# Transformer forward pass with mixed attention, retention, sparse attention and gated MLPs

A Trainium2 kernel in Tile, and a series of changes to it. Each change is traced through the code, then its result is given.

The kernel carries 256 tokens of width 1024 through its layers, with the residual kept in `self.x` in SBUF. `halves` loads a weight chunk into `raw` by DMA and splits each half of it into an F32R `whi` and `wlo` pair, and `mm3` sums three matmuls per product into one PSUM bank. `ws_chunk` computes a 256-feature chunk for all tokens at once, while `ws_chunks` computes several chunks in two passes of 128 tokens. `project_back` keeps four `accs` banks over all chunks of the contraction, holds the weights of the last three chunks, and then finishes the two token halves in turn. The framework derives all waits from the tile accesses and releases a slot when every access of its tile is done.

## The inputs

The reference program's inputs, by name, type and shape:

~~~text
x: float32 [1, 256, 1024]
mix_norm_g: float32 [1, 1024]
w_in: float32 [1, 1024, 8708]
b_forget: float32 [1, 4]
lambda_q1: float32 [1, 32]
lambda_k1: float32 [1, 32]
lambda_q2: float32 [1, 32]
lambda_k2: float32 [1, 32]
diff_norm_g: float32 [1, 64]
w_branch: float32 [1, 4, 256, 1024]
w_out: float32 [1, 1024, 1024]
mlp_norm_g: float32 [1, 1024]
w_up: float32 [1, 1024, 4096]
w_down: float32 [1, 4096, 1024]
final_norm_g: float32 [1024]
mix_norm_pre_2: float32 [2, 1024]
mix_norm_post_2: float32 [2, 1024]
ffn_norm_pre_2: float32 [2, 1024]
ffn_norm_post_2: float32 [2, 1024]
ffn_w_in_2: float32 [2, 1024, 5632]
ffn_w_out_2: float32 [2, 2816, 1024]
ret_w_in_2: float32 [1, 1024, 6144]
ret_w_out_2: float32 [1, 2048, 1024]
kv_norm_2: float32 [1024]
kv_w_2: float32 [1024, 1536]
cmp_pe_k_2: float32 [32, 64]
cmp_w1_k_2: float32 [2048, 256]
cmp_w2_k_2: float32 [256, 64]
cmp_pe_v_2: float32 [32, 64]
cmp_w1_v_2: float32 [2048, 256]
cmp_w2_v_2: float32 [256, 64]
nsa_w_in_2: float32 [1, 1024, 1072]
nsa_w_out_2: float32 [1, 1024, 1024]
rel_bias_2: float32 [32, 16]
~~~

## The kernel

This version passes the check below. Parts that the changes do not touch are left out, as marked.

~~~python
import math
from contextlib import ExitStack
import numpy as np
import concourse.bacc as bacc
import concourse.bass as bass
import concourse.tile as tile
from concourse import mybir
from concourse.bass_utils import run_bass_kernel_spmd
F32 = mybir.dt.float32
F32R = mybir.dt.float32r
BF = mybir.dt.bfloat16
AF = mybir.ActivationFunctionType
OP = mybir.AluOpType
AX = mybir.AxisListType
T = 256
D = 1024
KT = 8
EPS = 1e-6
NEG = -1e30
BIG = 1e30
FF = 4096
FFN = 2816
NFT = FFN // 128
SLOPES = [float(np.float32(2.0 ** (-8.0 * n / 16))) for n in range(1, 17)]
GAINS = ["mix_norm_g", "mlp_norm_g", "final_norm_g", "pre0", "post0", "fpre0", "fpost0", "kv", "pre1",
         "post1", "fpre1", "fpost1"]
NB = 386
def _ws(w):
    f = w.shape[1]
    return np.ascontiguousarray(
        w.reshape(KT, 128, f // 256, 2, 128).transpose(2, 1, 3, 0, 4).reshape(f // 256, 128, 2048))
def _as(w):
    k = w.shape[0]
    return np.ascontiguousarray(w.reshape(k // 256, 2, 128, 1024).transpose(0, 2, 1, 3).reshape(k // 256, 128, 2048))
def _an(w, n):
    f = w.shape[1]
    return np.ascontiguousarray(
        w.reshape(2, 4, 128, f // n, n).transpose(3, 0, 2, 1, 4).reshape(f // n * 2, 128, 4 * n))
# ... lines 39 to 47 left out
    def natural(m):
        return np.concatenate([m[:128, :128], m[128:, :]], 1)
    def keyed(m):
        return np.concatenate([m[:, :128].T, m[128:, 128:].T], 1)
# ... lines 52 to 79 left out
def _layout(p):
# ... lines 81 to 125 left out
    a["w_nq"] = _ws(q)
    g = w[:, 1024:].reshape(KT, 128, 16, 3).transpose(1, 0, 3, 2)
    a["w_ng"] = np.ascontiguousarray(g.reshape(128, KT * 48))
    a["w_no"] = _as(p["nsa_w_out_2"][0].reshape(2, 2, 4, 64, D).transpose(0, 2, 1, 3, 4).reshape(D, D))
    a["gains"] = np.stack([
# ... lines 131 to 138 left out
class Kernel:
    def __init__(self, nc, tc, I, out, dump=None):
        self.nc, self.tc, self.I, self.out = nc, tc, I, out
        self.dump = dump or (lambda *a: None)
        self.n_split = 0
    def pool(self, es, name, bufs=1, space=None):
        kw = {"space": space} if space else {}
        return es.enter_context(self.tc.tile_pool(name=name, bufs=bufs, **kw))
    def lo_engine(self):
        self.n_split += 1
        return self.nc.gpsimd if self.n_split % 2 else self.nc.vector
    def halves(self, name, i, width=2048):
        nc = self.nc
        raw = self.wraw.tile([128, 2048], F32, tag="raw", name="raw")
        nc.sync.dma_start(raw[:, :width], self.I[name][i])
        n = width // 2
        out = []
        for s in range(2):
            r = raw[:, s * n:(s + 1) * n]
            hi = self.wsp.tile([128, 1024], F32R, tag="whi", name="whi")
            lo = self.wsp.tile([128, 1024], F32R, tag="wlo", name="wlo")
            nc.scalar.activation(hi[:, :n], r, AF.Copy)
            self.lo_engine().tensor_tensor(lo[:, :n], r, hi[:, :n].bitcast(F32), op=OP.subtract)
            out.append((hi[:, :n], lo[:, :n]))
        return out
    def split(self, hi, lo, src, eng=None):
        self.nc.scalar.activation(hi, src, AF.Copy)
        (eng or self.nc.vector).tensor_tensor(lo, src, hi.bitcast(F32), op=OP.subtract)
    def mm3(self, out, lhs, rhs, start, stop):
        mm = self.nc.tensor.matmul
        mm(out, lhs[0], rhs[0], start=start, stop=False)
        mm(out, lhs[0], rhs[1], start=False, stop=False)
        mm(out, lhs[1], rhs[0], start=False, stop=stop)
    def ws_tile(self, out, half, x, nk=KT, c0=0):
        for k in range(nk):
            s = slice(c0 + k * 128, c0 + (k + 1) * 128)
            self.mm3(out, (half[0][:, s], half[1][:, s]), (x[0][:, k, :], x[1][:, k, :]), k == 0, k == nk - 1)
    def as_mm(self, out, x, k, w, start, stop, t):
        ts = slice(t * 128, (t + 1) * 128)
        self.mm3(out, (x[0][:, k, ts], x[1][:, k, ts]), w, start, stop)
    def bank(self):
        return self.ps.tile([128, 512], F32, tag="b", name="b")
    def bank2(self):
        return self.bank().rearrange("p (a t) -> p a t", a=2)
    def an_group(self, name, g, n, x):
        ps = [self.bank()[:, :n] for _ in range(2)]
        for c in range(2):
            for s, (hi, lo) in enumerate(self.halves(name, 2 * g + c, 4 * n)):
                for j in range(2):
                    k = c * 4 + s * 2 + j
                    w = (hi[:, j * n:(j + 1) * n], lo[:, j * n:(j + 1) * n])
                    for t in range(2):
                        self.as_mm(ps[t], x, k, w, k == 0, k == KT - 1, t)
        return ps
    def ws_chunk(self, name, i, x):
        ps = self.bank2()
        for j, half in enumerate(self.halves(name, i)):
            self.ws_tile(ps[:, j, :], half, x)
        return ps
    def ws_chunks(self, chunks, x):
        hs = [self.halves(name, i) for name, i in chunks]
        out = [self.bank2() for _ in chunks]
        for t in range(2):
            ts = slice(t * 128, (t + 1) * 128)
            xt = (x[0][:, :, ts], x[1][:, :, ts])
            for ps, h in zip(out, hs):
                for j in range(2):
                    self.ws_tile(ps[:, j, ts], h[j], xt)
        return out
    def as_t(self, acc, x, k, half, start, stop, t):
        for n in range(2):
            w = (half[0][:, n * 512:(n + 1) * 512], half[1][:, n * 512:(n + 1) * 512])
            self.as_mm(acc[n], x, k, w, start, stop, t)
    def project_back(self, name, nk, get, last, finish, before=None):
        accs = [[self.bank() for _ in range(2)] for _ in range(2)]
        n = nk // 2
        held = []
        for c in range(n):
            x, k0 = get(c)
            for s, half in enumerate(self.halves(name, c)):
                a = (x, k0 + s, half, c == 0 and s == 0, c == n - 1 and s == 1)
                if c < n - last:
                    for t in range(2):
                        self.as_t(accs[t], *a, t)
                else:
                    held.append(a)
        for t in range(2):
            for a in held:
                self.as_t(accs[t], *a, t)
            finish(t, accs[t])
    def gain(self, name):
        g = self.gp.tile([128, D], F32, tag="gain", name="gain")
        r = GAINS.index(name)
        self.nc.sync.dma_start(g, self.I["gains"][r:r + 1, :].to_broadcast([128, D]))
        return g
    def rstd(self, ss, n):
        nc, m = self.nc, ss.shape[1]
        ms = self.st.tile([128, m], F32, tag="ms", name="ms")
        nc.vector.tensor_scalar(ms, ss, 1.0 / n, EPS, op0=OP.mult, op1=OP.add)
        r = self.st.tile([128, m], F32, tag="rstd", name="rstd")
        nc.gpsimd.tensor_tensor(r, ms, self.mhalf[:, :m], op=OP.pow)
        return r
    def sumsq_rstd(self, halves, n):
        nc = self.nc
        ss = self.st.tile([128, 2], F32, tag="ss", name="ss")
        junk = self.jp.tile([128, 2, 512], BF, tag="junk", name="junk")
        nc.scalar.activation(junk[:, 0, :], halves[0], AF.Square, accum_out=ss[:, 0:1])
        if halves[1].space == bass.MemoryType.PSUM:
            nc.scalar.activation(junk[:, 1, :], halves[1], AF.Square, accum_out=ss[:, 1:2])
            nc.vector.tensor_scalar(ss[:, 0:1], ss[:, 0:1], n * EPS, None, op0=OP.add)
        else:
            nc.vector.tensor_tensor_reduce(junk[:, 1, :], halves[1], halves[1], 1.0, n * EPS, OP.mult, OP.add,
                                           ss[:, 1:2])
        ms = self.st.tile([128, 1], F32, tag="ms", name="ms")
        nc.vector.tensor_scalar(ms, ss[:, 0:1], ss[:, 1:2], 1.0 / n, op0=OP.add, op1=OP.mult)
        r = self.st.tile([128, 1], F32, tag="rstd", name="rstd")
        nc.gpsimd.tensor_tensor(r, ms, self.mhalf[:, :1], op=OP.pow)
        return r
    def new_x(self, pool=None, nk=KT):
        pool = pool or self.xp
        return (pool.tile([128, nk, T], F32R, tag="xh", name="xh"), pool.tile([128, nk, T], F32R, tag="xl", name="xl"))
    def transpose4(self, x, t, src, k0, rev=False):
        nc = self.nc
        ts = slice(t * 128, (t + 1) * 128)
        if rev:
            e = (1 - t) * 128
            ts = slice(e + 127, e - 1 if e else None, -1)
        ps = self.bank().rearrange("p (k t) -> p k t", k=4)
        for j in range(4):
            nc.tensor.transpose(ps[:, j, :], src[:, j * 128:(j + 1) * 128], self.ident)
        self.split(x[0][:, k0:k0 + 4, ts], x[1][:, k0:k0 + 4, ts], ps)
    def norm_t(self, t, outs):
        nc = self.nc
        src = [self.x[:, t, n * 512:(n + 1) * 512] for n in range(2)]
        r = self.sumsq_rstd(src, D)
        for g, x, rev in outs:
            xn = self.scr.tile([128, D], F32, tag="xn", name="xn")
            for n in range(2):
                s = slice(n * 512, (n + 1) * 512)
                nc.vector.scalar_tensor_tensor(xn[:, s], src[n], r, g[:, s], op0=OP.mult, op1=OP.mult)
                self.transpose4(x, t, xn[:, s], n * 4, rev)
    def post_t(self, t, acc, gain):
        nc = self.nc
        r = self.sumsq_rstd(acc, D)
        u = self.scr.tile([128, D], F32, tag="xn", name="xn")
        for n in range(2):
            s = slice(n * 512, (n + 1) * 512)
            nc.vector.scalar_tensor_tensor(u[:, s], acc[n], r, gain[:, s], op0=OP.mult, op1=OP.mult)
            (nc.vector if n else nc.gpsimd).tensor_tensor(self.x[:, t, s], u[:, s], self.x[:, t, s], op=OP.add)
    def run(self):
        nc, tc = self.nc, self.tc
        with ExitStack() as es:
# ... lines 291 to 301 left out
            self.x = self.rp.tile([128, 2, D], F32, name="res")
# ... lines 303 to 305 left out
            cm = self.cp.tile([128, 512], F32, name="cm")
            nc.sync.dma_start(cm, self.I["c_mat"])
            self.ident, self.uge, self.ule, self.ones = [cm[:, i * 128:(i + 1) * 128] for i in range(4)]
            self.mhalf = self.cp.tile([128, 8], F32, name="mhalf")
# ... lines 310 to 324 left out
    def pre(self, names, pools=(None,)):
        gains = [self.gain(n) for n in names]
        outs = []
        def norm(t):
            if not outs:
                outs.extend(self.new_x(p) for p in pools)
            self.norm_t(t, [(g, x, i == 0 and len(names) > 1) for i, (g, x) in enumerate(zip(gains, outs))])
        return norm, outs
    def block1_mix(self, xin):
        nc, I = self.nc, self.I
        with ExitStack() as es:
# ... lines 336 to 343 left out
            mk = cp.tile([128, 6, 384], BF, name="mk")
            nc.sync.dma_start(mk, I["c_mask"].rearrange("p (k c) -> p k c", k=6))
            cf = cp.tile([128, 4], F32, name="cf")
            nc.sync.dma_start(cf, I["c_fox"])
            sm = cp.tile([128, 196], F32, name="sm")
            nc.sync.dma_start(sm, I["small"].to_broadcast([128, 196]))
            v = cp.tile([128, 2, 4 * NB], F32, name="v")
# ... lines 351 to 354 left out
            def qk_load(i, qscale):
                t = qkp.tile([128, 2, 2, T], F32, tag="qk", name="qk")
                for s in range(2):
                    ps = self.ws_chunk("w_qk", 2 * i + s, xin)
                    if s == 0:
                        nc.scalar.activation(t[:, 0], ps, AF.Copy, scale=qscale)
                    else:
                        nc.vector.tensor_copy(t[:, 1], ps)
                return t
            y = [(yp.tile([128, 2, T], F32R, tag="yh", name="yh"), yp.tile([128, 2, T], F32R, tag="yl", name="yl"))
                 for _ in range(4)]
            mm = nc.tensor.matmul
            def av(pos, h, pt, vcol, first, last):
                rows = slice((h % 2) * 64, (h % 2) * 64 + 64)
                mm(pos[rows, 0:T], v[:, 0, vcol:vcol + 64], pt[:, 0:T], start=first, stop=False)
                mm(pos[rows, 128:T], v[:, 1, vcol:vcol + 64], pt[:, T:384], start=False, stop=last)
            qk = qk_load(0, 0.125)
            pos = None
            for h in range(4):
# ... lines 374 to 378 left out
                zes = sp.tile([128, 3, 384], F32, tag="s", name="s")
# ... lines 380 to 389 left out
                a = ptp.tile([128, 384], F32, tag="pt", name="pt")
# ... lines 391 to 397 left out
            def scores(q, k):
                ps = self.bank()
                mm(ps[:, 0:128], q[:, 0:128], k[:, 0:128], start=True, stop=True)
                mm(ps[:, 128:384], q[:, 128:T], k, start=True, stop=True)
                return ps
            SEG = (slice(0, 128), slice(128, 384))
            def masked_max(s, ps, bias, m):
                for t in range(2):
                    nc.vector.tensor_tensor_reduce(s[:, SEG[t]], ps[:, SEG[t]], bias[:, SEG[t]], 1.0, -3e38,
                                                   OP.add, OP.max, m[:, t:t + 1])
            def bias_of(kind, slope):
                b = bp.tile([128, 384], F32, tag="bias", name="bias")
                nc.gpsimd.tensor_scalar(b, mk[:, kind, :], -slope, None, op0=OP.mult)
                return b
            def transpose_p(p):
                ps = self.bank()
                for j in range(3):
                    nc.tensor.transpose(ps[:, j * 128:(j + 1) * 128], p[:, j * 128:(j + 1) * 128], self.ident)
                pt = ptp.tile([128, 384], F32, tag="pt", name="pt")
                nc.scalar.activation(pt, ps[:, :384], AF.Copy)
                return pt
            qks = [qk_load(1 + g, 0.125) for g in range(3)]
            for h in range(4):
                rows = slice((h % 2) * 64, (h % 2) * 64 + 64)
                s = sp.tile([128, 3, 384], F32, tag="s", name="s")
                m = self.st.tile([128, 3, 2], F32, tag="m3", name="m3")
# ... lines 424 to 426 left out
                nm = self.st.tile([128, 2], F32, tag="nm", name="nm")
                nc.vector.tensor_reduce(nm, m.rearrange("p g t -> p t g"), AX.X, OP.max, negate=True)
                z = self.st.tile([128, 2], F32, tag="z", name="z")
# ... lines 430 to 432 left out
                rz = self.st.tile([128, 2], F32, tag="rz", name="rz")
# ... lines 434 to 444 left out
            lam = self.st.tile([128, 4], F32, tag="lam", name="lam")
# ... lines 446 to 452 left out
            nlam = cp.tile([128, 1], F32, name="nlam")
            nc.vector.tensor_scalar(nlam, lam[:, 2:3], -linit, None, op0=OP.add)
            pd = self.bank().rearrange("p (t h d) -> p t h d", t=2, h=4)
            for h in range(4):
                bias = bias_of(0, SLOPES[4 + h])
                s = sp.tile([128, 3, 384], F32, tag="s", name="s")
                m = self.st.tile([128, 2, 2], F32, tag="m2", name="m2")
                z = self.st.tile([128, 4], F32, tag="z4", name="z4")
# ... lines 461 to 464 left out
                nm = self.st.tile([128, 4], F32, tag="nm4", name="nm4")
# ... lines 466 to 471 left out
                rz = self.st.tile([128, 4], F32, tag="rz4", name="rz4")
# ... lines 473 to 483 left out
            s = sp.tile([128, 3, 384], F32, tag="s", name="s").rearrange("p a c -> p (a c)")
# ... lines 485 to 487 left out
            ss = self.st.tile([128, 8], F32, tag="ss8", name="ss8")
# ... lines 489 to 502 left out
            f = self.st.tile([128, 2, 4], F32, tag="f", name="f")
            nc.vector.tensor_tensor(f, v[:, :, 1536:1540], sm[:, None, 128:132].to_broadcast([128, 2, 4]), op=OP.add)
            fe = self.st.tile([128, 2, 4], F32, tag="fe", name="fe")
# ... lines 506 to 508 left out
            lf = cp.tile([128, 2, 4, 32], F32, name="lf")
# ... lines 510 to 512 left out
            lf = lf.rearrange("p t h c -> p t (h c)")
            ps = self.bank()
            mm(ps[:, 0:128], lf[:, 0, :], self.ule, start=True, stop=True)
            mm(ps[:, 128:T], lf[:, 0, :], self.ones, start=True, stop=False)
            mm(ps[:, 128:T], lf[:, 1, :], self.ule, start=False, stop=True)
            ca = cp.tile([128, 2, T], F32, name="ca")
# ... lines 519 to 521 left out
            for h in range(4):
                rows = slice((h % 2) * 64, (h % 2) * 64 + 64)
                q, k = qk[rows, 0, h // 2, :], qk[rows, 1, h // 2, :]
                ps = self.bank()
                mm(ps[:, 0:128], q[:, 0:128], k[:, 0:128], start=True, stop=False)
                cr = slice(h * 32, h * 32 + 2)
                mm(ps[:, 0:128], ca[cr, 0, 0:128], ca[cr, 1, 0:128], start=False, stop=True)
                mm(ps[:, 128:384], q[:, 128:T], k, start=True, stop=False)
                mm(ps[:, 128:384], ca[cr, 0, 128:T], ca[cr, 1, :], start=False, stop=True)
                s = sp.tile([128, 3, 384], F32, tag="s", name="s")
                m = self.st.tile([128, 2], F32, tag="m1", name="m1")
                masked_max(s[:, 0, :], ps, mk[:, 4, :], m)
                nm = self.st.tile([128, 2], F32, tag="nm", name="nm")
                nc.vector.tensor_scalar(nm, m, -1.0, None, op0=OP.mult)
                z = self.st.tile([128, 2], F32, tag="z", name="z")
# ... lines 537 to 539 left out
                rz = self.st.tile([128, 2], F32, tag="rz", name="rz")
# ... lines 541 to 544 left out
                if h % 2 == 0:
                    pos = self.bank()[:, :T]
                av(pos, h, pt, 1024 + h * 64, True, True)
                if h % 2:
# ... lines 549 to 551 left out
            macc = mp.tile([128, KT, T], F32, name="macc")
            for i, n in enumerate((0, 1, 3, 2)):
                br = self.halves("w_branch", n)
                for d in range(4):
                    ps = self.ws_chunk("w_gate", n * 4 + d, xin)
                    g = gp.tile([128, 2, T], F32, tag="g", name="g")
                    nc.scalar.activation(g, ps, AF.Tanh, scale=0.5)
                    pb = self.bank2()
                    for j in range(2):
                        for k in range(2):
# ... lines 562 to 566 left out
                    if i == 0:
                        nc.vector.scalar_tensor_tensor(ms, g, 1.0, pb, op0=OP.add, op1=OP.mult)
                    else:
                        nc.vector.scalar_tensor_tensor(g, g, 1.0, pb, op0=OP.add, op1=OP.mult)
                        nc.gpsimd.tensor_tensor(ms, ms, g, op=OP.add)
            mx = self.new_x()
            for k in range(0, KT, 2):
                ms = macc[:, k:k + 2, :]
                nc.scalar.activation(mx[0][:, k:k + 2, :], ms, AF.Copy, scale=0.5)
# ... lines 576 to 578 left out
    def mix_out(self, mx, pool):
        nc = self.nc
        norm, nxt = self.pre(("mlp_norm_g",), (pool,))
        def finish(t, acc):
            for n in range(2):
                s = slice(n * 512, (n + 1) * 512)
                nc.vector.tensor_tensor(self.x[:, t, s], self.x[:, t, s], acc[n], op=OP.add)
            norm(t)
        self.project_back("w_out", KT, lambda c: (mx, 2 * c), 3, finish)
        return nxt[0]
    def mlp(self, xin):
        nc = self.nc
        gf = self.gain("final_norm_g")
        norm, nxt = self.pre(("pre0",))
        with ExitStack() as es:
            hp = self.pool(es, "mlp", 2)
            xh = self.pool(es, "mlph", 5)
            first = self.ws_chunks([("w_up", i) for i in range(3)], xin)
            def hidden(c):
                ps = first[c] if c < 3 else self.ws_chunk("w_up", c, xin)
                r = hp.tile([128, 2, T], F32, tag="r", name="r")
                nc.scalar.activation(r, ps, AF.Relu)
                s = hp.tile([128, 2, T], F32, tag="s", name="s")
                nc.vector.scalar_tensor_tensor(s, ps, 0.0, r, op0=OP.max, op1=OP.mult)
                h = self.new_x(xh, 2)
                self.split(h[0], h[1], s)
                return h
            def finish(t, acc):
                for n in range(2):
                    s = slice(n * 512, (n + 1) * 512)
                    nc.vector.tensor_tensor(self.x[:, t, s], self.x[:, t, s], acc[n], op=OP.add)
                src = [self.x[:, t, n * 512:(n + 1) * 512] for n in range(2)]
                r = self.sumsq_rstd(src, D)
                nc.vector.scalar_tensor_tensor(self.x[:, t, :], self.x[:, t, :], r, gf, op0=OP.mult, op1=OP.mult)
                norm(t)
            self.project_back("w_down", FF // 128, self.ahead(hidden, FF // 256), 3, finish)
        return nxt[0]
    def ahead(self, hidden, n):
        hs = {}
        def get(c):
            for i in range(c, n if c >= n - 4 else c + 2):
                if i not in hs:
                    hs[i] = hidden(i)
            return hs.pop(c), 0
        return get
    def retention(self, xin):
        nc, I = self.nc, self.I
        mm = nc.tensor.matmul
        with ExitStack() as es:
            cp = self.pool(es, "rc")
            tp = self.pool(es, "rt", 2)
            yp = self.pool(es, "ry", 4)
            cr = cp.tile([128, 4 * 384 + 4 * T], F32, name="cr")
            nc.sync.dma_start(cr, I["c_ret"])
            dm = cr[:, :1536].rearrange("p (h c) -> p h c", h=4)
            cs = cr[:, 1536:2048].rearrange("p (a t) -> p a t", a=2)
            sn = cr[:, 2048:].rearrange("p (a t) -> p a t", a=2)
            gpost = self.gain("post0")
            norm, nxt = self.pre(("fpre0",))
            first = self.ws_chunks([("w_rqk", i) for i in range(3)], xin)
            at = cp.tile([128, 4, 384], F32, name="at")
            for h in range(4):
                rot = []
                for s in range(2):
                    i = 2 * h + s
                    ps = first[i] if i < 3 else self.ws_chunk("w_rqk", i, xin)
                    a = tp.tile([128, 2, T], F32, tag=f"rot{s}", name="rot")
                    b = tp.tile([128, 2, T], F32, tag="rotb", name="rotb")
                    nc.vector.tensor_tensor(a, ps, cs, op=OP.mult)
                    for j in range(2):
                        nc.vector.tensor_tensor(b[:, j, :], ps[:, 1 - j, :], sn[:, j, :], op=OP.mult)
                    nc.gpsimd.tensor_tensor(a, a, b, op=OP.add)
                    rot.append(a)
                q, k = rot
                ps = self.bank()
                for j in range(2):
                    mm(ps[:, 0:T], k[:, j, 0:128], q[:, j, :], start=j == 0, stop=j == 1)
# ... lines 656 to 658 left out
            v = cp.tile([128, 2, 2048], F32, name="v")
            for g in range(4):
                ps = self.an_group("w_rv", g, 512, xin)
                for t in range(2):
                    nc.scalar.activation(v[:, t, g * 512:(g + 1) * 512], ps[t], AF.Copy)
            ys = []
            for g in range(4):
                ps = self.an_group("w_rg", g, 512, xin)
                sg = tp.tile([128, 2, 512], F32, tag="sg", name="sg", bufs=1)
                for t in range(2):
                    nc.scalar.activation(sg[:, t, :], ps[t], AF.Silu)
                vs = slice(g * 512, (g + 1) * 512)
                yx = self.new_x(yp, 4)
                ss = self.st.tile([128, 2], F32, tag="ss2", name="ss2")
                po = []
                for t in range(2):
                    p = self.bank()
                    mm(p, at[:, g, t * 128:t * 128 + 128], v[:, 0, vs], start=True, stop=t == 0)
                    if t:
                        mm(p, at[:, g, T:384], v[:, 1, vs], start=False, stop=True)
                    junk = self.jp.tile([128, 2, 512], BF, tag="junk", name="junk")
                    nc.scalar.activation(junk[:, 0, :], p, AF.Square, accum_out=ss[:, t:t + 1])
                    po.append(p)
                r = self.rstd(ss, 512)
                for t in range(2):
                    yn = tp.tile([128, 512], F32, tag="yn", name="yn")
                    nc.vector.scalar_tensor_tensor(yn, po[t], r[:, t:t + 1], sg[:, t, :], op0=OP.mult, op1=OP.mult)
                    self.transpose4(yx, t, yn, 0)
                ys.append(yx)
            def finish(t, acc):
                self.post_t(t, acc, gpost)
                norm(t)
            self.project_back("w_ro", 16, lambda c: (ys[c // 2], 2 * (c % 2)), 3, finish)
        return nxt[0]
    def ffn(self, xin, l, pre):
        nc = self.nc
        n = NFT // 2
        gpost = self.gain(f"fpost{l}")
        with ExitStack() as es:
            hp = self.pool(es, f"ffn{l}", 2)
            xh = self.pool(es, f"ffnh{l}", 5)
            first = self.ws_chunks([(f"w_fi{l}", i) for i in range(3)], xin)
            def hidden(c):
                ps = []
                for i in (2 * c, 2 * c + 1):
                    ps.append(first[i] if i < 3 else self.ws_chunk(f"w_fi{l}", i, xin))
                sg = hp.tile([128, 2, T], F32, tag="sg", name="sg")
                nc.scalar.activation(sg, ps[0], AF.Silu)
                s = hp.tile([128, 2, T], F32, tag="s", name="s")
                nc.vector.tensor_tensor(s, sg, ps[1], op=OP.mult)
                h = self.new_x(xh, 2)
                self.split(h[0], h[1], s)
                return h
            def finish(t, acc):
                self.post_t(t, acc, gpost)
                if pre:
                    pre[0](t)
                else:
                    for i in range(2):
                        s = slice(i * 512, (i + 1) * 512)
                        nc.sync.dma_start(self.out[t * 128:(t + 1) * 128, s], self.x[:, t, s])
            self.project_back(f"w_fo{l}", NFT, self.ahead(hidden, n), 3, finish)
        return pre and pre[1]
    def bias_rows(self):
        nc, I = self.nc, self.I
        dp = self.tc.dram_tile([16, 512], F32, name="rbrows")
        with ExitStack() as es:
            tp = self.pool(es, "tz")
            oh = tp.tile([32, 512], F32, name="oh")
            nc.sync.dma_start(oh, I["c_onehot"])
            rb = tp.tile([32, 16], F32, name="rb")
            nc.sync.dma_start(rb, I["rel"])
            ng = tp.tile([16, 512], F32, name="ng")
            nc.sync.dma_start(ng, I["c_negrow"])
            ps = self.bank()
            nc.tensor.matmul(ps[:16, :], rb, oh, start=True, stop=True)
            r = tp.tile([16, 512], F32, name="r")
# ... lines 736 to 738 left out
    def nsa(self, xkv, xq, xq_pool):
# ... lines 740 to 743 left out
        with ExitStack() as es:
# ... lines 745 to 747 left out
            tz = cp.tile([128, 16, T], F32, name="tz")
            rb = self.rbrows
            nc.sync.dma_start(tz, bass.AP(tensor=rb.tensor, offset=rb.offset + 128, ap=[[1, 128], [512, 16], [1, T]]))
            pe = tp.tile([128, 2, 16], F32, name="pe")
            nc.sync.dma_start(pe, I["c_pe"].rearrange("p (s m) -> p s m", s=2))
            w2 = tp.tile([128, 2, 2, 64], F32, name="w2")
            nc.sync.dma_start(w2, I["c_w2"].rearrange("p (s k c) -> p s k c", s=2, k=2))
            raw = tp.tile([128, KT * 48], F32, name="wng")
            nc.sync.dma_start(raw, I["w_ng"])
            wg = (tp.tile([128, KT, 48], F32R, name="wgh"), tp.tile([128, KT, 48], F32R, name="wgl"))
            self.split(wg[0], wg[1], raw.rearrange("p (k c) -> p k c", k=KT))
            kT = cp.tile([128, 2, 2, T], F32, name="kT")
            qT = cp.tile([128, 8, T], F32, name="qT")
            for b, ps in enumerate(self.ws_chunks([("w_kT", 0), ("w_kT", 1)], xkv)):
                nc.vector.tensor_copy(kT[:, b], ps)
            def queries(i):
                nc.scalar.activation(qT[:, 2 * i:2 * i + 2, :], self.ws_chunk("w_nq", i, xq), AF.Copy, scale=0.125)
            ps = self.an_group("w_kv", 1, 512, xkv)
            cd = tp.tile([128, 2, 8, 2, 64], F32, name="cd")
            for t in range(2):
                src = ps[t].rearrange("p (s d) -> p s d", s=8)
                nc.scalar.activation(cd[:, t, :, 0, :], src, AF.Copy)
                nc.vector.tensor_copy(cd[:, t, :, 1, :], src)
            queries(0)
            xc = []
            for s in range(2):
                xf = tp.tile([128, 16, 4, 15], F32, tag="xf", name="xf")
                for gp in range(2):
                    p = self.bank2()
                    for a in range(2):
                        for t in range(2):
                            nc.tensor.transpose(p[:, a, t * 128:(t + 1) * 128],
                                                cd[:, t, s * 4 + gp * 2 + a].rearrange("p u d -> p (u d)"), self.ident)
                    for a in range(2):
                        g = gp * 2 + a
                        for u in range(2):
                            rows = slice(u * 64, u * 64 + 64)
                            base = p[rows, a, u:u + 1]
                            src = bass.AP(tensor=base.tensor, offset=base.offset,
# ... lines 787 to 789 left out
                xs = (tp.tile([128, 16, 60], F32R, name=f"xch{s}"), tp.tile([128, 16, 60], F32R, name=f"xcl{s}"))
                self.split(xs[0], xs[1], xf.rearrange("p m g n -> p m (g n)"))
                xc.append(xs)
            ps = self.bank()[:, :96].rearrange("p (t c) -> p t c", t=2)
            for t in range(2):
                for k in range(KT):
                    self.as_mm(ps[:, t, :], xq, k, (wg[0][:, k, :], wg[1][:, k, :]), k == 0, k == KT - 1, t)
            gate = cp.tile([128, 2, 3, 16], F32, name="gate")
            gv = gate.rearrange("p t b h -> p t (b h)")
            nc.scalar.activation(gv, ps, AF.Tanh, scale=0.5)
            nc.vector.tensor_scalar(gv, gv, 1.0, 0.5, op0=OP.add, op1=OP.mult)
            kcT = cp.tile([128, 60], F32, name="kcT")
            vc4 = cp.tile([128, 4, 64], F32, name="vc4")
            for s in range(2):
                ps = self.bank()[:60, :T]
                for c in range(2):
                    for u, (hi, lo) in enumerate(self.halves("w_c" + "kv"[s] + "1", c)):
                        for j in range(4):
                            m = c * 8 + u * 4 + j
                            w = (hi[:, j * 256:(j + 1) * 256], lo[:, j * 256:(j + 1) * 256])
                            self.mm3(ps, (xc[s][0][:, m, :], xc[s][1][:, m, :]), w, m == 0, m == 15)
                queries(1 + s)
                hs = tp.tile([60, T], F32, tag="hs", name="hs")
                nc.scalar.activation(hs, ps, AF.Tanh, scale=0.5)
                nc.vector.tensor_scalar(hs, hs, 1.0, 0.5, op0=OP.add, op1=OP.mult)
                hd = tp.tile([60, T], F32, tag="hd", name="hd")
                nc.vector.tensor_tensor(hd, hs, ps, op=OP.mult)
                p = self.bank()[:, :120].rearrange("p (k c) -> p k c", k=2)
                for k in range(2):
                    nc.tensor.transpose(p[:, k, :], hd[:, k * 128:(k + 1) * 128], self.ident[:60, :60])
                hT = tp.tile([128, 2, 4, 32], F32, tag="hT", name="hT")
                nc.gpsimd.memset(hT, 0.0)
                nc.vector.tensor_copy(hT[:, :, :, :15], p.rearrange("p k (g n) -> p k g n", g=4))
                if s == 0:
                    p = self.bank()[:, :60]
                    for u in range(2):
                        for k in range(2):
                            mm(p[u * 64:u * 64 + 64, :], w2[:, 0, k, :], hT[:, k, :, :15], start=k == 0, stop=k == 1)
                    nc.vector.tensor_copy(kcT, p)
                else:
                    p = self.bank()[:, :T].rearrange("p (g d) -> p g d", g=4)
                    for r in range(4):
                        for g in range(4):
                            for k in range(2):
                                mm(p[r * 32:r * 32 + 32, g, :], hT[:, k, g, :], w2[:, 1, k, :], start=k == 0,
                                   stop=k == 1)
                    nc.vector.tensor_copy(vc4, p)
            vn = cp.tile([128, 2, 512], F32, name="vn")
            ps = self.an_group("w_kv", 0, 512, xkv)
            for t in range(2):
                nc.scalar.activation(vn[:, t, :], ps[t], AF.Copy)
            queries(3)
            e1.close()
            sp = self.pool(es, "ns", 3)
            ptp = self.pool(es, "npt", 3)
            pp = self.pool(es, "np")
            oT = self.new_x(xq_pool)
            pct = []
            for t in range(2):
                nk = 15 if t else 7
                s = sp.tile([128, 16, 32], F32, tag="s", name="s")
                nc.gpsimd.memset(s, 0.0)
                sv = s[:, :, 15 - nk:15]
                for pair in range(2):
                    for a in range(2):
                        g = pair * 2 + a
                        rows = slice(a * 64, a * 64 + 64)
                        ps = self.bank()[:, :4 * nk].rearrange("p (h n) -> p h n", h=4)
                        for r in range(4):
                            mm(ps[:, r, :], qT[rows, pair * 4 + r, t * 128:(t + 1) * 128],
# ... lines 860 to 862 left out
                m = self.st.tile([128, 16], F32, tag="m16", name="m16")
# ... lines 864 to 867 left out
                z = self.st.tile([128, 16], F32, tag="z16", name="z16")
                nc.vector.tensor_reduce(z, sv, AX.X, OP.add)
                nc.vector.tensor_scalar(z, z, float(np.finfo(np.float32).tiny), None, op0=OP.max)
                rz = self.st.tile([128, 16], F32, tag="rz16", name="rz16")
                nc.vector.reciprocal(rz, z)
                nc.vector.tensor_tensor(rz, rz, gate[:, t, 0, :], op=OP.mult)
                nc.vector.tensor_tensor(sv, sv, rz[:, :, None].to_broadcast([128, 16, nk]), op=OP.mult)
                p = self.bank()
                for g in range(4):
                    nc.tensor.transpose(p[:, g * 128:(g + 1) * 128],
                                        s[:, g * 4:g * 4 + 4, :].rearrange("p r n -> p (r n)"), self.ident)
                pt = pp.tile([128, 4, 4, 128], F32, name=f"pct{t}")
                nc.gpsimd.memset(pt, 0.0)
                for r in range(4):
                    rows = slice(r * 32, r * 32 + 32)
                    nc.scalar.activation(pt[rows, :, r, :], p[rows].rearrange("p (g q) -> p g q", g=4), AF.Copy)
                pct.append(pt)
            for pair in range(2):
                for t, r0, nr in ((0, 0, 4), (1, 0, 2), (1, 2, 2)):
                    L = 128 * (t + 1)
                    ts = slice(t * 128, (t + 1) * 128)
                    po = self.bank()[:, :nr * 128].rearrange("p (r q) -> p r q", r=nr)
                    for a in range(2):
                        rows = slice(a * 64, a * 64 + 64)
                        mm(po[rows], vc4[:, pair * 2 + a, :], pct[t][:, pair * 2 + a, r0:r0 + nr, :], start=True,
                           stop=False)
                    for b in range(2):
                        s = sp.tile([128, 2, nr, L], F32, tag="s", name="s")
                        sc = [self.bank().rearrange("p (r k) -> p r k", r=nr) for _ in range(2)]
                        for i in range(nr):
                            for a in range(2):
                                rows = slice(a * 64, a * 64 + 64)
                                mm(sc[a][:, i, :], qT[rows, pair * 4 + r0 + i, ts], kT[rows, b, pair, T - L:],
                                   start=True, stop=True)
                        m = self.st.tile([128, 2, nr], F32, tag="m8", name="m8")
                        nm = self.st.tile([128, 2, nr], F32, tag="nm8", name="nm8")
                        z = self.st.tile([128, 2, nr], F32, tag="z8", name="z8")
                        rz = self.st.tile([128, 2, nr], F32, tag="rz8", name="rz8")
# ... lines 906 to 918 left out
                        for a in range(2):
                            for i in range(nr):
                                nc.vector.tensor_scalar(s[:, a, i, :], s[:, a, i, :], rz[:, a, i:i + 1], None,
                                                        op0=OP.mult)
                            p = self.bank()
                            for kt in range(t + 1):
                                for i in range(nr):
# ... lines 926 to 928 left out
                            pt = ptp.tile([128, 512], F32, tag="pt", name="pt")
# ... lines 930 to 941 left out
            def finish(t, acc):
                self.post_t(t, acc, gpost)
                norm(t)
            self.project_back("w_no", KT, lambda c: (oT, 2 * c), 3, finish)
        return nxt[0]
def kernel(**inputs):
    arrays = _layout(inputs)
    nc = bacc.Bacc("TRN2", target_bir_lowering=False, num_devices=1)
    I = {n: nc.dram_tensor(n, a.shape, mybir.dt.from_np(a.dtype), kind="ExternalInput").ap() for n, a in arrays.items()}
    out = nc.dram_tensor("out", (T, D), F32, kind="ExternalOutput").ap()
    with tile.TileContext(nc) as tc:
        Kernel(nc, tc, I, out).run()
    r = run_bass_kernel_spmd(nc, [arrays], core_ids=[0])
    return r.results[0]["out"].reshape(1, T, D)
~~~

## The check

Each version is built for the chip and then run in the instruction-level simulator with its race detector on. The run must end, and the outputs must be finite and agree with the reference within bounds. A version can fail by a data race (a PSUM bank conflict among them), a semaphore race, a deadlock, NaN or inf, wrong values, a read of memory that it has not written, or a refusal by the build. The simulator fills memory that was never written with NaN and refuses most reads of bytes that still belong to an earlier tile. Tile gives a tile its slot at its first write; tiles of one tag take their slots in the order in which the code first writes them, while other ready work may be reordered; a deadlock over slots is found when the kernel is built.

## Change 1, to the kernel above

~~~diff
--- before.py
+++ after.py
@@ -701,7 +701,7 @@
             def hidden(c):
                 ps = []
                 for i in (2 * c, 2 * c + 1):
-                    ps.append(first[i] if i < 3 else self.ws_chunk(f"w_fi{l}", i, xin))
+                    ps.append(self.ws_chunk(f"w_fi{l}", i, xin))
                 sg = hp.tile([128, 2, T], F32, tag="sg", name="sg")
                 nc.scalar.activation(sg, ps[0], AF.Silu)
                 s = hp.tile([128, 2, T], F32, tag="s", name="s")
@@ -758,8 +758,8 @@
             self.split(wg[0], wg[1], raw.rearrange("p (k c) -> p k c", k=KT))
             kT = cp.tile([128, 2, 2, T], F32, name="kT")
             qT = cp.tile([128, 8, T], F32, name="qT")
-            for b, ps in enumerate(self.ws_chunks([("w_kT", 0), ("w_kT", 1)], xkv)):
-                nc.vector.tensor_copy(kT[:, b], ps)
+            for b in range(2):
+                nc.vector.tensor_copy(kT[:, b], self.ws_chunk("w_kT", b, xkv))
             def queries(i):
                 nc.scalar.activation(qT[:, 2 * i:2 * i + 2, :], self.ws_chunk("w_nq", i, xq), AF.Copy, scale=0.125)
             ps = self.an_group("w_kv", 1, 512, xkv)
~~~

In ffn, hidden now computes every chunk with its own ws_chunk call while the ws_chunks call that fills first stays, and in nsa the two kT chunks come from ws_chunk calls in a loop instead of one ws_chunks call. Two things are to be checked: whether the three banks written for first are freed for later bank() tiles, and whether both halves of kT receive the complete w_kT products.

`ws_chunks` writes three banks with 96 matmuls each: two passes of `t`, two `j`, eight `k`, three products. In `ffn` no line reads them now, so those matmuls are their only accesses, and each bank is released after its last one. `get(0)` then runs `hidden(0)` and `hidden(1)`, whose banks are read by `AF.Silu` and the multiply into `s`, and only afterwards does `as_t` first write the four `accs`. Neither reader waits on an acc. Four `accs` beside two chunk banks is what `hidden(2)` onward needs in the kernel above too.

`ws_chunk("w_kT", b, xkv)` runs 24 matmuls into `ps[:, 0, :]` and then 24 into `ps[:, 1, :]`. The second `start` clears the written bits of the whole bank but not its data, as the Trainium skill's PSUM page states. Group 0 has already ended, so its sums stay. `tensor_copy` waits for both groups and moves [128, 2, 256]; with `b` = 0 and 1 that is all 1024 columns of `kT`, each summed over the full eight `k`.

Verdict: it passes the check.

Result: the version passed the check.

## Change 2, to the kernel above

~~~diff
--- before.py
+++ after.py
@@ -593,9 +593,8 @@
         with ExitStack() as es:
             hp = self.pool(es, "mlp", 2)
             xh = self.pool(es, "mlph", 5)
-            first = self.ws_chunks([("w_up", i) for i in range(3)], xin)
             def hidden(c):
-                ps = first[c] if c < 3 else self.ws_chunk("w_up", c, xin)
+                ps = self.ws_chunk("w_up", c, xin)
                 r = hp.tile([128, 2, T], F32, tag="r", name="r")
                 nc.scalar.activation(r, ps, AF.Relu)
                 s = hp.tile([128, 2, T], F32, tag="s", name="s")
~~~

In mlp, the up-front ws_chunks call that produced the first three w_up chunks is removed, and hidden computes every chunk with ws_chunk. Two things are to be checked: whether the bank() tiles of hidden and the four accs of project_back can all get slots in the order of their first writes, and whether ws_chunk gives the same values for chunks 0 to 2 from a live xin.

`get(0)` runs `hidden(0)` and `hidden(1)`. Each writes one bank with 48 matmuls, and `AF.Relu` and the `scalar_tensor_tensor` into `s` read it. These and the split after them need slots of `r` and `s`, two each, and of `xh` and `xl`, five each; none waits on an acc. The four `accs` are first written after that, by `as_t`. From then on `hidden` adds one bank to four, the same five that chunks 3 to 15 need in the kernel above. `get(12)` completes the set of chunks 12 to 15, so four pairs wait in five slots. No acc blocks a bank that an acc itself needs.

`ws_chunk` sums 256 columns per group where `ws_chunks` summed 128 columns in each of two passes. A column receives the same three products for the same eight `k` in the same order, so the values agree. `hidden(15)` still reads `xin`, which keeps it live beyond chunk 2, and `norm` writes a different pair made by `new_x`.

Verdict: it passes the check.

Result: the version passed the check.

## Change 3, on top of change 1

~~~diff
--- before.py
+++ after.py
@@ -195,15 +195,16 @@
         for j, half in enumerate(self.halves(name, i)):
             self.ws_tile(ps[:, j, :], half, x)
         return ps
-    def ws_chunks(self, chunks, x):
-        hs = [self.halves(name, i) for name, i in chunks]
-        out = [self.bank2() for _ in chunks]
+    def an_groups(self, groups, n, x):
+        ws = [[h for c in range(2) for h in self.halves(name, 2 * g + c, 4 * n)] for name, g in groups]
+        out = [[None, None] for _ in groups]
         for t in range(2):
-            ts = slice(t * 128, (t + 1) * 128)
-            xt = (x[0][:, :, ts], x[1][:, :, ts])
-            for ps, h in zip(out, hs):
-                for j in range(2):
-                    self.ws_tile(ps[:, j, ts], h[j], xt)
+            for i, hs in enumerate(ws):
+                ps = out[i][t] = self.bank()[:, :n]
+                for k in range(KT):
+                    hi, lo = hs[k // 2]
+                    c = slice((k % 2) * n, (k % 2 + 1) * n)
+                    self.as_mm(ps, x, k, (hi[:, c], lo[:, c]), k == 0, k == KT - 1, t)
         return out
     def as_t(self, acc, x, k, half, start, stop, t):
         for n in range(2):
@@ -593,9 +594,8 @@
         with ExitStack() as es:
             hp = self.pool(es, "mlp", 2)
             xh = self.pool(es, "mlph", 5)
-            first = self.ws_chunks([("w_up", i) for i in range(3)], xin)
             def hidden(c):
-                ps = first[c] if c < 3 else self.ws_chunk("w_up", c, xin)
+                ps = self.ws_chunk("w_up", c, xin)
                 r = hp.tile([128, 2, T], F32, tag="r", name="r")
                 nc.scalar.activation(r, ps, AF.Relu)
                 s = hp.tile([128, 2, T], F32, tag="s", name="s")
@@ -635,13 +635,12 @@
             sn = cr[:, 2048:].rearrange("p (a t) -> p a t", a=2)
             gpost = self.gain("post0")
             norm, nxt = self.pre(("fpre0",))
-            first = self.ws_chunks([("w_rqk", i) for i in range(3)], xin)
             at = cp.tile([128, 4, 384], F32, name="at")
             for h in range(4):
                 rot = []
                 for s in range(2):
                     i = 2 * h + s
-                    ps = first[i] if i < 3 else self.ws_chunk("w_rqk", i, xin)
+                    ps = self.ws_chunk("w_rqk", i, xin)
                     a = tp.tile([128, 2, T], F32, tag=f"rot{s}", name="rot")
                     b = tp.tile([128, 2, T], F32, tag="rotb", name="rotb")
                     nc.vector.tensor_tensor(a, ps, cs, op=OP.mult)
@@ -697,7 +696,6 @@
         with ExitStack() as es:
             hp = self.pool(es, f"ffn{l}", 2)
             xh = self.pool(es, f"ffnh{l}", 5)
-            first = self.ws_chunks([(f"w_fi{l}", i) for i in range(3)], xin)
             def hidden(c):
                 ps = []
                 for i in (2 * c, 2 * c + 1):
@@ -838,7 +836,6 @@
             ps = self.an_group("w_kv", 0, 512, xkv)
             for t in range(2):
                 nc.scalar.activation(vn[:, t, :], ps[t], AF.Copy)
-            queries(3)
             e1.close()
             sp = self.pool(es, "ns", 3)
             ptp = self.pool(es, "npt", 3)
~~~

The method ws_chunks is replaced by an_groups, the first lists in mlp, retention and ffn are dropped in favour of ws_chunk for every chunk, and the queries(3) call in nsa is removed. Two things are to be checked: whether every slice of qT that the score matmuls read has been written, and whether no call of ws_chunks remains in the kernel.

`queries(i)` writes `qT[:, 2 * i:2 * i + 2, :]`. The calls left are `queries(0)` and `queries(1 + s)` for `s` = 0 and 1, so `i` takes 0, 1 and 2, and slices 0 to 5 of eight are written. The score matmul reads `qT[rows, pair * 4 + r, t * 128:(t + 1) * 128]` with `pair` in 0 to 1 and `r` in 0 to 3, which covers indices 0 to 7. At `t` = 0, `pair` = 1, `a` = 0, `r` = 2 the index is 6.

The first write gives `qT` its whole slot, but no instruction writes slices 6 and 7. Their bytes remain those of an earlier tile, and the matmul has no producer to wait for. The simulator refuses the read; a chip would score these heads with stale data.

The printed `ws_chunks` callers are the `first` lines of `mlp`, `retention` and `ffn`, all deleted here, and `nsa` uses `ws_chunk` in the version it starts from. The replaced method is harmless; the missing quarter of `qT` is what fails.

Verdict: it reads memory that it has not written, or goes out of bounds.

Result: the version read memory that it had not written, or went out of bounds.

~~~text
RuntimeError: Attempt to read data for sbuf tensor qT_8563 (id: 1146) accessed memory that's potentially conflicting with
  - xl_7711 (line 260, 
~~~

## Change 4, to the kernel above

~~~diff
--- before.py
+++ after.py
@@ -641,7 +641,7 @@
                 rot = []
                 for s in range(2):
                     i = 2 * h + s
-                    ps = first[i] if i < 3 else self.ws_chunk("w_rqk", i, xin)
+                    ps = self.ws_chunk("w_rqk", i, xin)
                     a = tp.tile([128, 2, T], F32, tag=f"rot{s}", name="rot")
                     b = tp.tile([128, 2, T], F32, tag="rotb", name="rotb")
                     nc.vector.tensor_tensor(a, ps, cs, op=OP.mult)
~~~

In retention, the rotary loop now computes every w_rqk chunk with ws_chunk, while the earlier ws_chunks call that fills first stays in place. Two things are to be checked: whether the three banks written for first become free for later bank() tiles, and whether ws_chunk gives the same q and k values for chunks 0 to 2 as the ws_chunks result did.

`first = self.ws_chunks([("w_rqk", i) for i in range(3)], xin)` writes three banks, each by four groups of 24 matmuls. No line of the rotary loop reads them any more, so a bank's accesses end with its last matmul and its slot is released there. Each `ws_chunk` in the loop then takes one bank, which the multiply by `cs` and the two multiplies by `sn` read on the vector engine before it too is released. The loop no longer keeps chunks 1 and 2 waiting in PSUM while chunk 0 is rotated, so it needs no more banks at once than the kernel above.

`ws_chunks` filled a bank as four groups of 128 columns; `ws_chunk` fills it as two groups of 256. Either way a column sums three products for `k` = 0 to 7 in that order, and each group ends before the next `start`. That `start` clears written bits and leaves data, by the Trainium skill's PSUM page. `an_group("w_rv", g, 512, xin)` comes later, so `xin` is live and unchanged for chunks 0 to 2.

Verdict: it passes the check.

Result: the version passed the check.

## Change 5, on top of change 1

~~~diff
--- before.py
+++ after.py
@@ -195,15 +195,16 @@
         for j, half in enumerate(self.halves(name, i)):
             self.ws_tile(ps[:, j, :], half, x)
         return ps
-    def ws_chunks(self, chunks, x):
-        hs = [self.halves(name, i) for name, i in chunks]
-        out = [self.bank2() for _ in chunks]
+    def an_groups(self, groups, n, x):
+        ws = [[h for c in range(2) for h in self.halves(name, 2 * g + c, 4 * n)] for name, g in groups]
+        out = [[None, None] for _ in groups]
         for t in range(2):
-            ts = slice(t * 128, (t + 1) * 128)
-            xt = (x[0][:, :, ts], x[1][:, :, ts])
-            for ps, h in zip(out, hs):
-                for j in range(2):
-                    self.ws_tile(ps[:, j, ts], h[j], xt)
+            for i, hs in enumerate(ws):
+                ps = out[i][t] = self.bank()[:, :n]
+                for k in range(KT):
+                    hi, lo = hs[k // 2]
+                    c = slice((k % 2) * n, (k % 2 + 1) * n)
+                    self.as_mm(ps, x, k, (hi[:, c], lo[:, c]), k == 0, k == KT - 1, t)
         return out
     def as_t(self, acc, x, k, half, start, stop, t):
         for n in range(2):
@@ -593,9 +594,8 @@
         with ExitStack() as es:
             hp = self.pool(es, "mlp", 2)
             xh = self.pool(es, "mlph", 5)
-            first = self.ws_chunks([("w_up", i) for i in range(3)], xin)
             def hidden(c):
-                ps = first[c] if c < 3 else self.ws_chunk("w_up", c, xin)
+                ps = self.ws_chunk("w_up", c, xin)
                 r = hp.tile([128, 2, T], F32, tag="r", name="r")
                 nc.scalar.activation(r, ps, AF.Relu)
                 s = hp.tile([128, 2, T], F32, tag="s", name="s")
@@ -635,13 +635,12 @@
             sn = cr[:, 2048:].rearrange("p (a t) -> p a t", a=2)
             gpost = self.gain("post0")
             norm, nxt = self.pre(("fpre0",))
-            first = self.ws_chunks([("w_rqk", i) for i in range(3)], xin)
             at = cp.tile([128, 4, 384], F32, name="at")
             for h in range(4):
                 rot = []
                 for s in range(2):
                     i = 2 * h + s
-                    ps = first[i] if i < 3 else self.ws_chunk("w_rqk", i, xin)
+                    ps = self.ws_chunk("w_rqk", i, xin)
                     a = tp.tile([128, 2, T], F32, tag=f"rot{s}", name="rot")
                     b = tp.tile([128, 2, T], F32, tag="rotb", name="rotb")
                     nc.vector.tensor_tensor(a, ps, cs, op=OP.mult)
@@ -697,7 +696,6 @@
         with ExitStack() as es:
             hp = self.pool(es, f"ffn{l}", 2)
             xh = self.pool(es, f"ffnh{l}", 5)
-            first = self.ws_chunks([(f"w_fi{l}", i) for i in range(3)], xin)
             def hidden(c):
                 ps = []
                 for i in (2 * c, 2 * c + 1):
~~~

The method ws_chunks is replaced by an_groups, and mlp, retention and ffn lose their first lists, so that mlp and retention, like ffn already, compute every chunk with ws_chunk. Two things are to be checked: whether no use of ws_chunks or first remains in the kernel, and whether the bank() tiles of hidden and the accs of project_back can all get slots in first-write order.

The three deleted `first` lines are the `ws_chunks` calls of `mlp`, `retention` and `ffn`. In `mlp` the line becomes `ps = self.ws_chunk("w_up", c, xin)`, in `retention` `ps = self.ws_chunk("w_rqk", i, xin)`, and in the version it starts from `ffn` and the `kT` loop of `nsa` already call `ws_chunk`. Each printed reader of `first` has thus been replaced, and the new `an_groups` only takes the place of a method whose printed callers are gone.

`get(0)` runs `hidden(0)` and `hidden(1)` before `as_t` first writes the four `accs`. A chunk bank is read by `AF.Relu` and the product into `s` in `mlp`, or by `AF.Silu` and the multiply in `ffn`. In `hidden(0)` and `hidden(1)` these readers and the split after them need free slots of `r` or `sg`, `s`, and the five-slot `xh` and `xl`, and no acc, so the early banks return first. Afterwards four `accs` stand beside one chunk bank in `mlp` and two in `ffn`, which the later chunks of the kernel above need as well. In `retention`, each chunk bank is freed by its three vector multiplies.

Verdict: it passes the check.

Result: the version passed the check.

## Change 6, on top of change 1

~~~diff
--- before.py
+++ after.py
@@ -701,7 +701,7 @@
             def hidden(c):
                 ps = []
                 for i in (2 * c, 2 * c + 1):
-                    ps.append(self.ws_chunk(f"w_fi{l}", i, xin))
+                    ps.append(first[i] if i < 3 else self.ws_chunk(f"w_fi{l}", i, xin))
                 sg = hp.tile([128, 2, T], F32, tag="sg", name="sg")
                 nc.scalar.activation(sg, ps[0], AF.Silu)
                 s = hp.tile([128, 2, T], F32, tag="s", name="s")
~~~

In ffn, hidden takes the first three w_fi chunks from first again and calls ws_chunk only for the later ones. Two things are to be checked: whether the banks of first keep their data until hidden reads them while the accs of project_back and later chunks also get slots, and whether the whi and wlo slots can hold all three chunks through both passes of ws_chunks.

`ws_chunks` gives its three banks slots at their first writes in pass `t` = 0. `hidden(0)` reads `first[0]` through `AF.Silu` and `first[1]` through the multiply; `hidden(1)` reads `first[2]` and a bank of `ws_chunk` for chunk 3. A bank is released only after these reads, so nothing overwrites it earlier. The four `accs` are first written later, by `as_t` after `get(0)`. The readers and the split after them need `sg` and `s`, two slots each, and `xh` and `xl`, five each, and none of them waits on an acc, so no circle closes. Chunks 4 to 21 then use two banks beside four `accs`.

`halves` is called three times before the first matmul, which makes six `whi` and six `wlo` tiles, all read again in pass `t` = 1. `project_back` asks for the same number: `held` keeps the halves of `c` = 8, 9 and 10 until its final loop, and that loop exists in the passing kernel. `wsp` therefore likely has at least six slots per tag. `raw` is read by the split alone, by no matmul.

Verdict: it passes the check.

Result: the version passed the check.
